# A change to a kernel

A Trainium2 kernel in Tile. Each change is traced through the code before it is run; then its result is given, and at the end why.

## The inputs

From the reference program:

~~~python
D_MODEL = 2048
BATCH = 1
SEQ = 1024
DEPTH = 1
GRID_W = 64
CTX_LEN = 256
N_MOD = 6
ATT_HEADS = 8
ATT_HEAD_DIM = 64
ATT_V_DIM = 2 * ATT_HEAD_DIM
QK_WIDTH = ATT_HEADS * 2 * ATT_HEAD_DIM
ATT_WIDTH = ATT_HEADS * ATT_V_DIM
Q_BLOCK = 128
ROPE_BASE = 10000.0
AXIS_ROT = ATT_HEAD_DIM // 2
POOL_WINDOWS = (2, 4, 8, 16)
POOL_GROUPS = len(POOL_WINDOWS)
POOL_WIDTH = D_MODEL // 4
POOL_GROUP_DIM = POOL_WIDTH // POOL_GROUPS
CONV_WIDTH = D_MODEL // 4
CONV_K = 3
MIX_WIDTH = ATT_WIDTH + POOL_WIDTH + CONV_WIDTH
IN_WIDTH = 2 * QK_WIDTH + ATT_WIDTH + POOL_WIDTH + 3 * CONV_WIDTH
SPLIT_POINTS = (QK_WIDTH, 2 * QK_WIDTH, 2 * QK_WIDTH + ATT_WIDTH,
                2 * QK_WIDTH + ATT_WIDTH + POOL_WIDTH,
                2 * QK_WIDTH + ATT_WIDTH + POOL_WIDTH + CONV_WIDTH,
                2 * QK_WIDTH + ATT_WIDTH + POOL_WIDTH + 2 * CONV_WIDTH)
N_EXPERTS = 16
EXPERT_FF = 1024
CAP_FACTOR = 2
EPS = 1e-6
kernel_name = 'hybrid_parallel_group_dit_block'
def setup_inputs(seed: int = 0) -> dict:
    key = jax.random.key(seed)
    ks = jax.random.split(key, 24)
    nrm = lambda k, s: jax.random.normal(k, s, jnp.float32)
    D, L = D_MODEL, DEPTH
    return {
        'x': nrm(ks[0], (BATCH, SEQ, D)),
        'c': nrm(ks[1], (BATCH, D)),
        'ctx': nrm(ks[2], (BATCH, CTX_LEN, D)),
        'c_ctx': nrm(ks[3], (D,)),
        'w_ada': nrm(ks[4], (L, D, N_MOD * D)) * (0.5 * D ** -0.5),
        'b_ada': nrm(ks[5], (L, N_MOD * D)) * 0.02,
        'norm1_g': 1.0 + 0.02 * nrm(ks[6], (L, D)),
        'norm2_g': 1.0 + 0.02 * nrm(ks[7], (L, D)),
        'w_in': nrm(ks[8], (L, D, IN_WIDTH)) * D ** -0.5,
        'w_out': nrm(ks[9], (L, MIX_WIDTH, D)) * MIX_WIDTH ** -0.5,
        'lambda_q1': 0.1 * nrm(ks[10], (L, ATT_HEAD_DIM)),
        'lambda_k1': 0.1 * nrm(ks[11], (L, ATT_HEAD_DIM)),
        'lambda_q2': 0.1 * nrm(ks[12], (L, ATT_HEAD_DIM)),
        'lambda_k2': 0.1 * nrm(ks[13], (L, ATT_HEAD_DIM)),
        'subln_g': 1.0 + 0.02 * nrm(ks[14], (L, ATT_V_DIM)),
        'pool_w': nrm(ks[15], (L, POOL_GROUPS, POOL_GROUP_DIM, POOL_GROUP_DIM)) * POOL_GROUP_DIM ** -0.5,
        'pool_scale': 1.0 + 0.1 * nrm(ks[16], (L, POOL_WIDTH)),
        'conv_w': nrm(ks[17], (L, CONV_K, CONV_WIDTH)) * CONV_K ** -0.5,
        'w_router': nrm(ks[18], (L, D, N_EXPERTS)) * D ** -0.5,
        'w_gate': nrm(ks[19], (L, N_EXPERTS, D, EXPERT_FF)) * D ** -0.5,
        'w_up': nrm(ks[20], (L, N_EXPERTS, D, EXPERT_FF)) * D ** -0.5,
        'w_down': nrm(ks[21], (L, N_EXPERTS, EXPERT_FF, D)) * EXPERT_FF ** -0.5,
        'final_g': 1.0 + 0.02 * nrm(ks[22], (D,)),
    }
def setup_inputs(seed=0):
    import zlib
    import numpy as np
    out = dict(_drawn_inputs(seed))
    spreads = {}
    factors = {'norm1_g': 6.595,
     'norm2_g': 28.19,
     'lambda_q1': 200.0,
     'lambda_k1': 2.9,
     'lambda_q2': 47.152,
     'lambda_k2': 25.696,
     'subln_g': 174.259,
     'pool_scale': 22.465,
     'final_g': 22.914,
     'ctx': 2.851,
     'c_ctx': 4.211}
    for name, (base, spread) in spreads.items():
        noise = np.random.default_rng([zlib.crc32(name.encode()), seed]).standard_normal(out[name].shape)
        drawn = base * np.exp(spread * noise) if base else spread * noise
        out[name] = __import__('jax').numpy.asarray(drawn.astype(out[name].dtype))
    for name, factor in factors.items():
        out[name] = (out[name] * factor).astype(out[name].dtype)
    return out
~~~

## The kernel

This version passes the check below. Parts that the changes do not touch are left out, as marked.

~~~python
from contextlib import ExitStack
import numpy as np
import concourse.bass as bass
import concourse.tile as tile
from concourse import mybir
from concourse._compat import with_exitstack
F32 = mybir.dt.float32
F32R = mybir.dt.float32r
BF16 = mybir.dt.bfloat16
I32 = mybir.dt.int32
U32 = mybir.dt.uint32
AF = mybir.ActivationFunctionType
ALU = mybir.AluOpType
AX = mybir.AxisListType.X
PSUM = bass.MemoryType.PSUM
DRAM = bass.MemoryType.DRAM
P = 128
D = 2048
KT = D // P
SEQ = 1024
CTX = 256
NKEY = CTX + SEQ
NA = 768
QB = 256
NQB = SEQ // QB
HEADS = 8
# ... lines 27 to 90 left out
def shape_consts():
# ... lines 92 to 102 left out
    t = np.arange(SEQ)
    row, col = (t // 64).astype(np.float32), (t % 64).astype(np.float32)
# ... lines 105 to 108 left out
    sinT = np.concatenate([-s, s, -s, s], axis=0)
    rope = np.stack([cosT, sinT]).astype(np.float32)
    inv_cnt = np.zeros((4, SEQ), np.float32)
    for g, w in enumerate(POOL_WINDOWS):
        lo = np.clip(t - w // 2, 0, SEQ)
        hi = np.clip(t + w - w // 2, 0, SEQ)
        inv_cnt[g] = np.float32(1.0) / (hi - lo).astype(np.float32)
    return np.ascontiguousarray(cst), rope, inv_cnt
def bcast(ap, n=P):
    return bass.AP(tensor=ap.tensor, offset=ap.offset, ap=[[0, n]] + [list(a) for a in ap.ap])
def raw(ap):
    return ap.bitcast(F32)
class Pools:
    def __init__(self, tc):
        self.tc = tc
        self.open = {}
    def __call__(self, name, bufs=1, side=None, space=None):
        kw = {}
        if side:
            kw["side"] = side
        if space is not None:
            kw["space"] = space
        if space is not DRAM:
            kw["reuse_waits"] = "tile"
        g = self.tc.tile_pool(name=name, bufs=bufs, **kw)
        p = g.__enter__()
        self.open[name] = g
        return p
    def close(self, *names):
        for n in names:
            self.open.pop(n).__exit__(None, None, None)
    def close_all(self):
        for n in list(self.open)[::-1]:
            self.close(n)
def nosync(tc, later, earlier):
    if earlier is not None:
        tc.add_manual_dep(later.ins, earlier.ins.name,
                          mybir.DependencyInfo(mybir.DependencyClass.NoSync, mybir.DependencyReason.DATA),
                          reason="accumulation groups of one bank in order")
def block_kernel(tc, I, out, dbg=None):
    nc = tc.nc
    pe, act, dve, gp, sp = nc.tensor, nc.scalar, nc.vector, nc.gpsimd, nc.sync
    mk = Pools(tc)
    dbg = dbg or {}
    def mm(o, l, r, start=True, stop=True):
# ... lines 154 to 160 stand in the diff
    zS = [dr.tile([P, SEQ], F32, name=f"zS{g}") for g in range(4)]
    mixS = [dr.tile([HEADS, P, QB], F32, name=f"mixS{b}") for b in range(NQB)]
    mixP = [dr.tile([P, 2, 8, QB], F32R, name=f"mixP{b}") for b in range(NQB)]
    sclS = [dr.tile([HEADS * 2, P], F32, name=f"sclS{b}") for b in range(NQB)]
    rowS = dr.tile([48, P], F32, name="rowS")
    acc = dr.tile([SEQ, D], F32, name="acc")
    h2S = dr.tile([SEQ, D], F32, name="h2S")
    cp = mk("const", side="left")
    cst = cp.tile([P, 291], F32, name="cst")
    sp.dma_start(cst, I["cst"])
    ident, sel2, sel16, onec, mhalf = cst[:, 0:128], cst[:, 128:130], cst[:, 130:146], cst[:, 146:147], cst[:, 147:163]
    anti = cst[:, 163:291]
    hC = mk("hC", bufs=8, side="left")
    wA = mk("wA", bufs=1, side="left")
    adap = mk("adap", bufs=2, side="left")
    xc_pool = mk("xc", bufs=1, side="left")
    adump = mk("adump", bufs=1, side="left")
    ada2 = [mk("ada2", bufs=T["ada2"], side="left")]
    vecs = adump.tile([P, 512], F32, name="vecs", tag="ada_s")
    va, vb, lam_in = vecs[:, 0:128], vecs[:, 128:256], vecs[:, 256:512].rearrange("p (j n) -> p j n", j=4)
    gp.dma_start(vb[0:16], I["c"].rearrange("o (r c) -> (o r) c", c=P))
    gp.dma_start(vb[16:32], I["c_ctx"].rearrange("(r c) -> r c", c=P))
    gp.dma_start(va[0:96], I["b_ada"].rearrange("o (r c) -> (o r) c", c=P))
    gp.dma_start(va[96:112], I["norm1_g"].rearrange("o (r c) -> (o r) c", c=P))
    act.dma_start(va[112:128], I["norm2_g"].rearrange("o (r c) -> (o r) c", c=P))
    act.dma_start(vb[32:33], I["subln_g"])
    act.dma_start(vb[33:37], I["pool_scale"].rearrange("o (r c) -> (o r) c", c=P))
    act.dma_start(vb[37:49], I["conv_w"].rearrange("o k (r c) -> (o k r) c", c=P))
    act.dma_start(vb[49:65], I["final_g"].rearrange("(r c) -> r c", c=P))
    for j, n in enumerate(("lambda_q1", "lambda_k1", "lambda_q2", "lambda_k2")):
        gp.dma_start(lam_in[:, j], bcast(I[n][0]))
    colA = cp.tile([P, P], F32, name="colA")
    colB = cp.tile([P, 65], F32, name="colB")
    b_col = colA[:, 0:96]
    g1_col = colA[:, 96:112]
    g2_col = colA[:, 112:128]
    sg_col = colB[:, 32:33]
    psc_col = colB[:, 33:37]
    cw_col = colB[:, 37:49]
    fg_col = colB[:, 49:65]
    st = cp.tile([P, KT, 32], F32, name="st")
    neglam = cp.tile([P, 1], F32, name="neglam")
    mods = cp.tile([P, 6, KT], F32, name="mods")
    modc = cp.tile([P, 2, KT], F32, name="modc")
    a_x = cp.tile([P, KT], F32, name="a_x")
    a_c = cp.tile([P, KT], F32, name="a_c")
    s0C, ssC = (st[:, i:i + 2].rearrange("p k (a h q) -> p (k a) h q", a=2, h=HEADS) for i in (0, 2))
# ... lines 208 to 214 left out
    pada = mk("pada", bufs=1, side="right", space=PSUM)
    pga = mk("pga", bufs=2, side="right", space=PSUM)
# ... lines 217 to 236 left out
    def ada_block(m, j):
        pm = pada.tile([P, 512], F32, name="ada_ps", tag="ada")
        for hb in range(2):
            c0 = m * D + j * 512 + hb * 256
            for u in range(4):
# ... lines 242 to 244 left out
                sp.dma_start(wt, w_ada[u * 512:(u + 1) * 512, c0:c0 + 256].rearrange("(k p) n -> p k n", p=P))
                for g in range(4):
                    mm(pm[32 * g:32 * g + 32, hb * 256:hb * 256 + 256], st[:, 4 * u + g, :], wt[:, g, :],
                       start=(u == 0), stop=(u == 3))
        sb = adump.tile([P, 512], F32, name="ada_s", tag="ada_s")
        act.copy(sb, pm)
        pc = pada.tile([P, 512], F32, name="ada_pc", tag="ada")
        for q in range(4):
            mm(pc[:, 2 * q:2 * q + 2], sb[:, q * P:(q + 1) * P], sel2)
        v = pc[:, 0:8].rearrange("p (q s) -> p s q", s=2)
        ks = slice(4 * j, 4 * j + 4)
        bc = b_col[:, m * KT + 4 * j:m * KT + 4 * j + 4]
        dve.tensor_tensor(mods[:, m, ks], v[:, 0, :], bc, op=ALU.add)
        dve.tensor_tensor(modc[:, m, ks], v[:, 1, :], bc, op=ALU.add)
        dve.scalar_tensor_tensor(a_x[:, ks], mods[:, 1, ks], 1.0, g1_col[:, ks], op0=ALU.add, op1=ALU.mult)
        dve.scalar_tensor_tensor(a_c[:, ks], modc[:, 1, ks], 1.0, g1_col[:, ks], op0=ALU.add, op1=ALU.mult)
    def weighted_rows(wap, c0, cols):
        accs = [p.tile([P, 1024], F32, name="ada_a", tag="ada_a", bufs=1) for _, _, p, _ in cols]
        for k in range(KT):
            wt = wt_pools[ada_n[0] % len(wt_pools)].tile([P, 1024], F32, name="ada_w", tag="ada_w")
            ada_n[0] += 1
            sp.dma_start(wt, wap[k * P:(k + 1) * P, c0:c0 + 1024])
            for (col, eng, _, _), a in zip(cols, accs):
# ... lines 268 to 276 left out
        for (_, _, _, dst), a in zip(cols, accs):
# ... lines 278 to 282 left out
    def ada_late(m, j):
        ks = slice(8 * j, 8 * j + 8)
        yield from weighted_rows(w_ada, m * D + j * 1024, [(lambda k: st[:, k, 0:1], dve, ev, mods[:, m, ks])])
        dve.tensor_tensor(mods[:, m, ks], mods[:, m, ks], b_col[:, m * KT + 8 * j:m * KT + 8 * j + 8], op=ALU.add)
    def ada_shift(j):
        ks = slice(8 * j, 8 * j + 8)
        yield from weighted_rows(w_ada, j * 1024, [(lambda k: st[:, k, 0:1], dve, ev, mods[:, 0, ks]),
                                                   (lambda k: st[:, k, 1:2], gp, adx, modc[:, 0, ks])])
        for m in (mods, modc):
            dve.tensor_tensor(m[:, 0, ks], m[:, 0, ks], b_col[:, ks], op=ALU.add)
    def bias_late():
        yield from weighted_rows(w_in, OFF_P, [(lambda k: mods[:, 0, k:k + 1], dve, ev, bias_pg)])
    hA = mk("hA", bufs=1, side="right")
# ... lines 296 to 302 left out
    def rms_stats(xt, j, dump):
# ... lines 304 to 309 left out
        gp.tensor_tensor(rst[:, j:j + 1], ssq[:, j:j + 1], mhalf[:, 0:1], op=ALU.pow)
    def input_tile(i):
        src = I["x"][0, i * P:(i + 1) * P] if i < 6 else I["ctx"][0, (i - 6) * P:(i - 5) * P]
        xt = [hC.tile([P, 1024], F32, name="xt", tag="hc") for _ in range(2)]
# ... lines 314 to 319 left out
        gp.tensor_tensor(rst[:, i:i + 1], ssq[:, i:i + 1], mhalf[:, 0:1], op=ALU.pow)
        for hf in range(2):
            dve.tensor_scalar(xt[hf], xt[hf], rst[:, i:i + 1], None, op0=ALU.mult)
        for g in range(4):
# ... lines 324 to 327 left out
            if i < 6:
                for q in range(2):
                    eng = act.copy if q % 2 == 0 else dve.tensor_copy
                    eng(xT2[2 * g + q][:, :, i * P:(i + 1) * P],
                        t[:, 2 * q * P:2 * (q + 1) * P].rearrange("p (k n) -> p k n", n=P))
            else:
                eng = act.copy if g % 2 == 0 else dve.tensor_copy
# ... lines 335 to 356 left out
    def shift_columns():
        sh = ev.tile([P, 2, 512], F32R, name="sh", tag="e_hl", bufs=1)[:, 0, 0:4 * KT].rearrange("p (k f) -> p k f", f=4)
        for i, m in enumerate((mods, modc)):
            act.copy(sh[:, :, i], m[:, 0])
            dve.tensor_tensor(sh[:, :, 2 + i], m[:, 0], raw(sh[:, :, i]), op=ALU.subtract)
        for k in range(KT):
            gp.tensor_copy(hx[k][0][:, NA:NA + 4], raw(sh[:, k]))
    last_w = [None]
    def w_unit(wap, k0, c0, n, pool, rbufs, sbufs, lo_eng):
        nk = 1024 // n
        r = pool.tile([P, nk, n], F32, name="w_raw", tag="w_raw", bufs=rbufs)
        last_w[0] = sp.dma_start(r, wap[k0 * P:(k0 + nk) * P, c0:c0 + n].rearrange("(k p) n -> p k n", p=P))
        s = pool.tile([P, 2, nk, n], F32R, name="w_split", tag="w_split", bufs=sbufs)
        act.copy(s[:, 0], r)
        lo_eng.tensor_tensor(s[:, 1], r, raw(s[:, 0]), op=ALU.subtract)
        return s
    class ChunkA:
# ... lines 374 to 379 left out
        def step(self, k):
# ... lines 381 to 386 left out
            for wl, hh, hcx, ns, first, last in ((0, hi, ch, 4, True, False), (0, lo, cl, 0, False, False), (1, hi, ch, 2, False, True)):
                w = s[:, wl, k % 8, :]
                n = 256 + (ns if self.shift else 0)
                mm(self.x1, w, hh[:, 0:512], **fl(first, last))
                mm(self.x2[:, 0:n], w, hh[:, 512:512 + n], **fl(first, last))
                if self.with_ctx:
                    mm(self.c, w, hcx[:, k % 4, :], **fl(first, last))
# ... lines 394 to 412 left out
    ev = mk("ev", bufs=1, side="left")
    adx = mk("adx", bufs=1, side="left")
    cosA = ev.tile([P, NA], F32, name="cosA")
    sinA = ev.tile([P, NA], F32, name="sinA")
    sp.dma_start(cosA, I["rope"][0, :, 0:NA])
    sp.dma_start(sinA, I["rope"][1, :, 0:NA])
    def hl_store(src, n, scale, dst, pool, bufs, key=None, bias=None, tag="e_hl"):
        p = pool.tile([P, 2, 512], F32R, name=tag, tag=tag, bufs=bufs)
        if bias is not None:
            act.activation(p[:, 0, :n], src, AF.Identity, bias=bias)
            dve.scalar_tensor_tensor(p[:, 1, :n], src, bias, raw(p[:, 0, :n]), op0=ALU.add, op1=ALU.subtract)
        else:
            act.activation(p[:, 0, :n], src, AF.Copy, scale=scale)
            if isinstance(scale, float) and scale == 1.0:
                dve.tensor_tensor(p[:, 1, :n], src, raw(p[:, 0, :n]), op=ALU.subtract)
            else:
                dve.scalar_tensor_tensor(p[:, 1, :n], src, scale, raw(p[:, 0, :n]), op0=ALU.mult, op1=ALU.subtract)
        step = P // len(dst)
        for i, d in enumerate(dst):
            sp.dma_start(raw(d), raw(p[i * step:(i + 1) * step, :, :n]))
        written.add(key)
    def evac(ps, n, pool, bias=None):
        r = pool.tile([P, 512], F32, name="e_raw", tag="e_raw", bufs=2 if pool is ev else 3)
        if bias is None:
            act.copy(r[:, :n], ps)
        else:
            act.activation(r[:, :n], ps, AF.Identity, bias=bias)
        return r
    def rope_start(ps, n, pool, bias=None):
        r = evac(ps, n, pool, bias)
        sw = pool.tile([P, 512], F32, name="e_sw", tag="e_sw", bufs=2)
        for b in range(4):
            act.copy(sw[32 * b:32 * b + 32, :n], r[32 * (b ^ 1):32 * (b ^ 1) + 32, :n])
        return r, sw
    def rope_end(r, sw, n, cos, sin, scale, dst, pool, bufs, key=None):
        dve.tensor_tensor(r[:, :n], r[:, :n], cos, op=ALU.mult)
        gp.tensor_tensor(sw[:, :n], sw[:, :n], sin, op=ALU.mult)
        dve.tensor_tensor(r[:, :n], r[:, :n], sw[:, :n], op=ALU.add)
        hl_store(r[:, :n], n, scale, dst, pool, bufs, key)
    later = []
    written = set()
    def run_later(keep=0):
        while len(later) > keep:
            later.pop(0)()
    def evac_k(h, ps, n, tok0, cos, sin, bias):
# ... lines 458 to 464 stand in the diff
    def evac_v(h, ps, n, key0, bias):
        r = evac(ps, n, ev, bias)
        t = tr_bank("trV")
        for q in range(n // P):
            pe.transpose(t[:, q * P:(q + 1) * P], r[:, q * P:(q + 1) * P], ident)
        hl_store(t[:, :n], n, 1.0, [vS[h][:, :, key0:key0 + n]], ev, 1)
    def evac_plain(ps, n, dst, pool):
        sp.dma_start(dst, evac(ps, n, pool)[:, :n])
    def finish_k(c, h):
        bx, bc = c.biases()
        evac_k(h, c.x1, 512, 0, cosA[:, 0:512], sinA[:, 0:512], bx)
        evac_k(h, c.x2[:, 0:256], 256, 512, cosA[:, 512:NA], sinA[:, 512:NA], bx)
        hl_store(c.c, CTX, 1.0, [kS[h][:, :, 0:CTX]], ev, 1, bias=bc)
    def finish_v(c, h):
        bx, bc = c.biases()
        evac_v(h, c.c, CTX, 0, bc)
        evac_v(h, c.x1, 512, CTX, bx)
        evac_v(h, c.x2[:, 0:256], 256, CTX + 512, bx)
    def finish_plain(c, dst):
        evac_plain(c.x1, 512, dst[:, 0:512], ev)
        evac_plain(c.x2[:, 0:256], 256, dst[:, 512:NA], ev)
    def run_chunk(*args):
        c = ChunkA(*args)
        for k in range(KT):
            c.step(k)
        run_later()
        return c
    rows_left = [ada_shift(0), ada_shift(1), bias_late()] + [ada_late(m, j) for m in (2, 3, 4, 5) for j in range(2)]
    rows_now = []
    def next_rows(start=True):
        if rows_now:
            for _ in rows_now.pop():
                pass
        if start and rows_left:
            rows_now.append(rows_left.pop(0))
            next(rows_now[0])
    for g in range(2):
        finish_plain(first[g], pS[g])
    next_rows()
    for n, (g, off, dst) in enumerate([(2, OFF_P, pS), (3, OFF_P, pS)] + [(g, OFF_GB, gbS) for g in range(4)]):
        finish_plain(run_chunk(off + g * P, False, False), dst[g])
        if n == T["sh1"]:
            next_rows()
        if n == T["sh2"]:
            next_rows(False)
            shift_columns()
            next_rows()
    for h in range(HEADS):
# ... lines 513 to 518 left out
    for h in range(HEADS):
        finish_v(run_chunk(OFF_V + h * P, True), h)
        if h % 2:
            if h == HEADS - 1:
# ... lines 523 to 528 left out
    def prep_b():
        for j in range(4):
            hb.append((hc_tile(f"hbh{j}"), hc_tile(f"hbl{j}")))
        for i in range(2):
            xt = xb_pool.tile([P, D], F32, name="xt_b", tag="xn")
            sp.dma_start(xt, I["x"][0, NA + i * P:NA + (i + 1) * P])
            dump = [xb_pool.tile([P, D // 4], BF16, name="dump_b", tag="dump") for _ in range(4)]
            rms_stats(xt, 8 + i, dump)
            dve.tensor_scalar(xt, xt, rst[:, 8 + i:9 + i], None, op0=ALU.mult)
            cs = slice(i * P, (i + 1) * P)
            for j in range(4):
                t = tr_bank("trb")
                for q in range(4):
                    k = 4 * j + q
                    pe.transpose(t[:, q * P:(q + 1) * P], xt[:, k * P:(k + 1) * P], ident)
                hi, lo = hb[j]
                for q in range(4):
                    k = 4 * j + q
                    tq = t[:, q * P:(q + 1) * P]
                    act.activation(hi[:, q, cs], tq, AF.Identity, bias=mods[:, 0, k:k + 1], scale=a_x[:, k:k + 1])
                    sc = xb_pool.tile([P, P], F32, name="xb_t", tag="xb_t", bufs=2)
                    dve.tensor_scalar(sc, tq, a_x[:, k:k + 1], mods[:, 0, k:k + 1], op0=ALU.mult, op1=ALU.add)
                    dve.tensor_tensor(lo[:, q, cs], sc, raw(hi[:, q, cs]), op=ALU.subtract)
    for h in range(HEADS):
        c = run_chunk(OFF_Q + h * P)
        bx, _ = c.biases()
        evac_q(h, c.x1, 512, 0, cosA[:, 0:512], sinA[:, 0:512], bx)
        evac_q(h, c.x2[:, 0:256], 256, 512, cosA[:, 512:NA], sinA[:, 512:NA], bx)
        if h % 2:
            next_rows()
        if h == 1:
            prep_b()
    for g in range(4):
        c = run_chunk(OFF_GC + g * P)
        bx, _ = c.biases()
        gcr = xb_pool.tile([P, NA], F32, name="gcr", tag="gcr")
        act.activation(gcr[:, 0:512], c.x1, AF.Identity, bias=bx)
        act.activation(gcr[:, 512:NA], c.x2[:, 0:256], AF.Identity, bias=bx)
        c = run_chunk(OFF_X + g * P)
        bx, _ = c.biases()
        dve.scalar_tensor_tensor(gcr[:, 0:512], c.x1, bx, gcr[:, 0:512], op0=ALU.add, op1=ALU.mult)
        dve.scalar_tensor_tensor(gcr[:, 512:NA], c.x2[:, 0:256], bx, gcr[:, 512:NA], op0=ALU.add, op1=ALU.mult)
        sp.dma_start(zS[g][:, 0:NA], gcr)
    while rows_left or rows_now:
        next_rows()
    run_later()
    dve.scalar_tensor_tensor(mods[:, 4], mods[:, 4], 1.0, g2_col, op0=ALU.add, op1=ALU.mult)
    t = tr_bank("trm")
    pe.transpose(t[0:48, 0:P], mods[:, 2:5].rearrange("p m k -> p (m k)"), ident)
    mrow = xb_pool.tile([P, D], F32, name="mrow", tag="xn")[0:48, 0:P]
    act.copy(mrow, t[0:48, 0:P])
    sp.dma_start(rowS, mrow)
    mk.close("xb", "ev", "adap", "hA", "pga", "pada")
    wB = mk("wB", bufs=1, side="left")
    evB = mk("evB", bufs=1, side="left")
    pgm = mk("pgm", bufs=1, side="left", space=PSUM)
# ... lines 585 to 591 stand in the diff
    wtp = mk("wtp", bufs=1, side="right")
    wring = wtp.ring(24 * 1024)
    asm = mk("asm", bufs=2, side="right")
    jobs, unit_list, unit_tiles = [], [], {}
    pos = {"job": 0, "unit": 0, "tick": 0, "gen": None, "half": 0, "pool": None}
    due = []
    LOOK = T["look"]
    def add_job(gen, units, *args):
        jobs.append(lambda: gen(*args))
        unit_list.extend(units)
    def next_unit():
        i = pos["unit"]
        pos["unit"] += 1
        for j in range(i, min(i + LOOK, len(unit_list))):
            if j not in unit_tiles:
                unit_tiles[j] = w_unit(*unit_list[j], (wA, wB)[j // 2 % 2], 2, 2, dve if j < T["wdve"] else gp)
        return unit_tiles.pop(i)
    def features(parts, finish, hook):
        half = pos["half"]
        pos["half"] = 1 - half
        o = gm[:, half * QB:(half + 1) * QB]
        n = 0
        for u in range(2):
            s = next_unit()
            for kk in range(8):
                hi, lo = parts[2 * u + kk // 4]
                for wl, hh in ((0, hi), (0, lo), (1, hi)):
                    mm(o, s[:, wl, kk, :], hh[:, kk % 4, :], start=(n == 0), stop=(n == 3 * KT - 1))
                    n += 1
                if hook and kk % 4 == 3:
                    hook()
                yield
        finish(o)
    def tokens(b, c, hook):
        out_start(b, c)
        o = (pos["pool"].tile([P, 512], F32, name="gm2", tag="gm2") if pos["pool"] else gm).rearrange("p (q n) -> p q n", q=2)
        n = 0
        for j in MIX_ORDER:
            s = next_unit()
            for kk in range(4):
                n += 1
                hi, lo = mix_parts[b][j]
                for qt in range(2):
                    t = slice(qt * P, (qt + 1) * P)
                    mm(o[:, qt], hi[:, kk, t], s[:, 0, kk, :], start=(n == 1 and qt == 0), stop=False)
                    mm(o[:, qt], hi[:, kk, t], s[:, 1, kk, :], start=False, stop=False)
                    mm(o[:, qt], lo[:, kk, t], s[:, 0, kk, :], start=False, stop=(n == KT))
# ... lines 639 to 652 left out
    def after(n, f, kind="b"):
# ... lines 654 to 676 left out
        def tile(self, shape, dt, name, tag, bufs):
            return evB.tile([P, 2, QB] if len(shape) == 3 else [P, QB], dt, name=name, tag=tag, bufs=bufs)
    evb = EvB()
    NB = SEQ - NA
    def b_k(h, ps):
        r, sw = rope_start(ps, NB, evb)
        after(T["a_rope"], lambda: rope_end(r, sw, NB, cosB, sinB, 1.0, [kS[h][:, :, CTX + NA:NKEY]], evb, T["ehl"], ("k", h)))
    def b_v(h, ps):
        r = evac(ps, NB, evb)
        def rest():
# ... lines 687 to 689 left out
            hl_store(t[:, :NB], NB, 1.0, [vS[h][:, :, CTX + NA:NKEY]], evb, T["ehl"], ("v", h))
# ... lines 691 to 694 left out
    def b_p(g, ps):
        evac_plain(ps, NB, pS[g][:, NA:SEQ], evb)
        written.add(("p", g))
    def b_gb(g, ps):
        evac_plain(ps, NB, gbS[g][:, NA:SEQ], evb)
        written.add(("gb", g))
    gcr_b = {}
    def b_gc(g, ps):
        gcr_b[g] = evB.tile([P, QB], F32, name="gcrb", tag="gcrb")
        act.copy(gcr_b[g], ps)
    def b_x(g, ps):
        r = gcr_b.pop(g)
        dve.tensor_tensor(r, r, ps, op=ALU.mult)
        sp.dma_start(zS[g][:, NA:SEQ], r)
# ... lines 709 to 714 left out
    def pool_load(g, b):
        assert ("p", g) in written
        t0 = b * QB
        x = evB.tile([P, WP], F32, name="pl_x", tag="pl_x", bufs=T["plx"])
        a, e = max(t0 - HALO, 0), min(t0 + QB + HALO, SEQ)
        if a > t0 - HALO:
            gp.memset(x[:, 0:HALO], 0.0)
        if e < t0 + QB + HALO:
            gp.memset(x[:, WP - HALO:WP], 0.0)
        sp.dma_start(x[:, a - t0 + HALO:e - t0 + HALO], pS[g][:, a:e])
        biased = x[:, a - t0 + HALO:min(e, NA) - t0 + HALO]
        act.activation(biased, biased, AF.Identity, bias=bias_pg[:, g:g + 1])
        cn = evB.tile([P, QB], F32, name="pl_c", tag="pl_c", bufs=T["plc"])
        sp.dma_start(cn, bcast(I["inv_cnt"][g, t0:t0 + QB]))
        return lambda: pool_block(g, b, x, cn)
    def pool_block(g, b, x, cn):
        w = POOL_WINDOWS[g]
        y = evB.tile([P, WP], F32, name="pl_y", tag="pl_y", bufs=3)
        gp.tensor_tensor(y[:, 1:WP], x[:, 0:WP - 1], x[:, 1:WP], op=ALU.add)
        lo, hi, sh = 1, WP, 1
        while 2 * sh < w:
            y2 = evB.tile([P, WP], F32, name="pl_y", tag="pl_y", bufs=3)
            gp.tensor_tensor(y2[:, lo + sh:hi - sh], y[:, lo:hi - 2 * sh], y[:, lo + 2 * sh:hi], op=ALU.add)
            lo, hi, sh, y = lo + sh, hi - sh, 2 * sh, y2
        m = y[:, HALO:HALO + QB]
        gp.tensor_tensor(m, m, cn, op=ALU.mult)
        gp.tensor_tensor(m, m, x[:, HALO:HALO + QB], op=ALU.subtract)
        def rest():
            t = tr_bank("trp")
            mm(t[:, 0:QB], pw[:, g], m)
            hl_store(t[:, 0:QB], QB, psc_col[:, g:g + 1], [mixP[b][:, :, g, :]], evb, T["mhl"], ("m", b, g), tag="m_hl")
        after(T["a_pool"], rest)
    def conv_load(g, b):
        assert ("gb", g) in written
        t0 = b * QB
        W = QB + 2
        z = evB.tile([P, W], F32, name="cv_z", tag="pl_x", bufs=T["plx"])
        a, e = max(t0 - 1, 0), min(t0 + QB + 1, SEQ)
        if a > t0 - 1:
            gp.memset(z[:, 0:1], 0.0)
        if e < t0 + QB + 1:
            gp.memset(z[:, W - 1:W], 0.0)
        sp.dma_start(z[:, a - t0 + 1:e - t0 + 1], zS[g][:, a:e])
        gb = evB.tile([P, QB], F32, name="cv_b", tag="pl_c", bufs=T["plc"])
        sp.dma_start(gb, gbS[g][:, t0:t0 + QB])
        return lambda: conv_block(g, b, z, gb)
    def conv_block(g, b, z, gb):
        y = evB.tile([P, QB], F32, name="e_out", tag="e_out", bufs=T["eo"])
        act.activation(y, z[:, 0:QB], AF.Copy, scale=cw_col[:, g:g + 1])
        dve.scalar_tensor_tensor(y, z[:, 1:1 + QB], cw_col[:, 4 + g:5 + g], y, op0=ALU.mult, op1=ALU.add)
        dve.scalar_tensor_tensor(y, z[:, 2:2 + QB], cw_col[:, 8 + g:9 + g], y, op0=ALU.mult, op1=ALU.add)
        if b < 3:
            dve.scalar_tensor_tensor(y, gb, bias_pg[:, 4 + g:5 + g], y, op0=ALU.add, op1=ALU.mult)
# ... lines 768 to 774 stand in the diff
    turns += [(h, 3) for h in range(HEADS) if h != 6]
    steps = [(h, b, qt) for h, b in turns for qt in range(2)]
    NS = len(steps)
    visit = []
# ... lines 779 to 790 stand in the diff
        gp.dma_start(t, vS[v[0]][:, l].rearrange("p (k e) -> p k e", e=P))
        V_[v, l] = t
# ... lines 793 to 811 stand in the diff
            r = dve.tensor_reduce(nm, s, axis=AX, op=ALU.max, negate=True)
            if T["nsy"]:
                nosync(tc, r, last_stt[0])
            e = ep.tile([P, NKEY], F32, name=f"e{m}", tag=f"e{m}", bufs=(T["e0b"], 4 - T["e0b"])[m])
            ssum = s0C[:, b, h, qt:qt + 1] if m == 0 else asm.tile([P, 1], F32, name="s1", tag="s1")
            act.activation(e, s, AF.Exp, bias=nm, scale=1.0, accum_out=ssum)
            E_[i, m] = (e, ssum)
    def combine(i):
        h, b, qt = steps[i]
        (e0, s0), (e1, s1) = E_[i, 0], E_.pop((i, 1))
        cf = asm.tile([P, 1], F32, name="cf", tag="cf")
        dve.reciprocal(cf, s1)
        dve.tensor_scalar(cf, cf, s0, neglam, op0=ALU.mult, op1=ALU.mult)
        dve.tensor_scalar(cf, cf, 2.0 ** 100, -(2.0 ** 100), op0=ALU.min, op1=ALU.max)
        for lo, hi in ((0, T["csplit"]), (T["csplit"], NKEY)):
            if hi > lo:
                last_stt[0] = dve.scalar_tensor_tensor(e0[:, lo:hi], e1[:, lo:hi], cf, e0[:, lo:hi], op0=ALU.mult, op1=ALU.add)
    def turn(i, gi):
        h, b, qt = steps[i]
        if qt == 0 and gi == 0:
            W_[h, b] = [[wring.tile([P, e - a, QB], F32R, name=f"wt{x}") for x in "hl"] for a, e in GROUPS]
        a, e = GROUPS[gi]
        e0 = E_[i, 0][0]
        t = tr_bank("trw")
        for k in range(a, e):
            pe.transpose(t[:, (k - a) * P:(k - a + 1) * P], e0[:, k * P:(k + 1) * P], ident)
        tv = t[:, 0:(e - a) * P].rearrange("p (k n) -> p k n", n=P)
        hi, lo = (w[:, :, qt * P:(qt + 1) * P] for w in W_[h, b][gi])
        act.copy(hi, tv)
        dve.tensor_tensor(lo, tv, raw(hi), op=ALU.subtract)
    def value(i):
        h, b, qt = steps[i]
        wt = W_.pop((h, b))
        vh, vl = V_[visit[i], 0], V_[visit[i], 1]
        o = tr_bank("av")[:, 0:QB]
        n = 0
        for gi, (a, e) in enumerate(GROUPS):
            for k in range(a, e):
                hi, lo = wt[gi][0][:, k - a, :], wt[gi][1][:, k - a, :]
                for vv, ww in ((vh, hi), (vh, lo), (vl, hi)):
                    mm(o, vv[:, k, :], ww, start=(n == 0), stop=(n == 29))
                    n += 1
        at = asm.tile([P, QB], F32, name="at", tag="at")
        dve.tensor_scalar(at, o, 2.0 ** 77, -(2.0 ** 77), op0=ALU.min, op1=ALU.max)
        sp.dma_start(mixS[b][h], at)
        def rest():
# ... lines 858 to 860 left out
            for qt in range(2):
                act.activation(asm.tile([P, P], BF16, name="sq", tag="sq"), t[:, qt * P:(qt + 1) * P], AF.Square,
# ... lines 863 to 866 left out
        last = heads_done[b] == HEADS
# ... lines 868 to 876 left out
    def norm_scales(b):
        sm = cp.tile([P, 5, 16], F32, name="nsm", tag="nsm")
        ss, r0, msk, v, rs = (sm[:, i] for i in range(5))
        def scales():
# ... lines 881 to 886 left out
            gp.tensor_tensor(rs, v, mhalf, op=ALU.pow)
            after(T["a_n1" if b else "z_n1"], rows, "n")
        def rows():
            dve.tensor_tensor(rs, rs, msk, op=ALU.mult)
            dve.tensor_tensor(rs, rs, r0, op=ALU.mult)
            after(T["a_n2"], turned, "n")
        def turned():
# ... lines 894 to 916 left out
    def split_mix(b, j):
        hi, lo = hc_tile(f"mxh{b}_{j}"), hc_tile(f"mxl{b}_{j}")
        if j >= 2:
            assert all(("m", b, g) in written for g in range(4 * j - 8, 4 * j - 4))
            gp.dma_start(hi, mixP[b][:, 0, 4 * j - 8:4 * j - 4, :])
            gp.dma_start(lo, mixP[b][:, 1, 4 * j - 8:4 * j - 4, :])
        else:
# ... lines 924 to 927 left out
            act.copy(hi, r)
# ... lines 929 to 933 left out
    def out_start(b, c):
        rows = I["x"][0, b * QB:(b + 1) * QB].rearrange("(q p) n -> p q n", p=P)
# ... lines 936 to 943 left out
        if b == 3 and c == 0:
            x1t[b] = pm["ln"].tile([P, 2, D], F32, name="x1", tag="x1q")
            sp.dma_start(x1t[b], rows)
            ln3_start()
        elif b < 3:
            x1t[b, c] = pm["mxp"].tile([P, 2, QB], F32, name="x1", tag="x1", bufs=2)
            sp.dma_start(x1t[b, c], rows[:, :, c * QB:(c + 1) * QB])
    def out_finish(b, c, ps):
        cols = slice(c * QB, (c + 1) * QB)
        y = pm["mxp"].tile([P, 2, QB], F32, name="oy", tag="oy", bufs=2)
        for qt in range(2):
            dve.tensor_tensor(y[:, qt], ps[:, qt], gate[0], op=ALU.mult)
        x1 = x1t[b][:, :, cols] if b == 3 else x1t.pop((b, c))
        dve.tensor_tensor(x1, x1, y, op=ALU.add)
        dst = acc[b * QB:(b + 1) * QB].rearrange("(q p) n -> p q n", p=P)
        if b < 3:
            sp.dma_start(dst[:, :, cols], x1)
        elif c % 4 == 3:
            cols = slice((c - 3) * QB, (c + 1) * QB)
            sp.dma_start(dst[:, :, cols], x1t[b][:, :, cols])
        if b == 3:
            ln3_part(2 * c + 1)
        if c == D // QB - 1:
            rows_done.add(b)
    def job_b(f, off, i, hook=None):
        add_job(features, [(w_in, k, off + i * P, P) for k in (0, 8)], hb, lambda ps: f(i, ps), hook)
    kv_jobs = [[(b_k, OFF_K, h), (b_v, OFF_V, h)] for h in range(HEADS)]
    pcj = [[(b_p, OFF_P, g), (b_gb, OFF_GB, g), (b_gc, OFF_GC, g), (b_x, OFF_X, g)] for g in range(4)]
    pc = sum(pcj, [])
    qj = [(b_q, OFF_Q, h) for h, b in turns if b == 3]
    seq = kv_jobs[0] + kv_jobs[1]
    seq += kv_jobs[2] + kv_jobs[3] + pc[0:5]
    seq += kv_jobs[4] + kv_jobs[5] + pc[5:10]
    seq += kv_jobs[6] + kv_jobs[7] + pc[10:16]
    seq += qj
    for n, (f, off, i) in enumerate(seq):
        job_b(f, off, i, mix_hook(0, 2) if n == len(seq) - 1 else None)
    for b in range(NQB):
        for c in range(D // QB):
            add_job(tokens, [(w_out, 4 * j, c * QB, QB) for j in MIX_ORDER], b, c,
                    mix_hook(b + 1) if c == D // QB - 1 and b < NQB - 1 else None)
    FIRST = T["first"]
    RATE = [T["r0"] if i % 2 == 0 else T["r1"] for i in range(NS - T["nlate"])]
    RATE += [T["q0"] if i % 2 == 0 else T["q1"] for i in range(NS - T["nlate"], NS)]
    if True:
        fill(T["f0"])
        sp.dma_start(cosB, I["rope"][0, :, NA:SEQ])
        sp.dma_start(sinB, I["rope"][1, :, NA:SEQ])
# ... lines 992 to 1000 stand in the diff
        LEAD = T["lead"]
        for i in range(1, LEAD + 1):
            if steps[i][2] == 0:
                load_q(*steps[i][:2])
        for i in range(LEAD):
            score(i)
            fill(T["f3"])
            combine(i)
        want = [0.0]
        waiting = None
        for i in range(NS):
            h, b, qt = steps[i]
            owed = RATE[i]
            def part(x):
                want[0] += owed * x
                n = max(int(want[0]), 0)
                want[0] -= fill(n, True)
            nxt = i + LEAD if i + LEAD < NS else None
            nn = i + LEAD + 1 if i + LEAD + 1 < NS else None
            if nn and steps[nn][2] == 0:
# ... lines 1021 to 1035 stand in the diff
                        if visit[waiting] != visit[i]:
                            load_v(visit[i], 1)
                        waiting = None
                    if i + 2 < NS and visit[i + 2] != visit[i]:
                        load_v(visit[i + 2], 0)
                elif op[0] == "T":
                    turn(i, int(op[1]))
                elif op == "C" and nxt:
                    combine(nxt)
            E_.pop((i, 0))
            if qt == 1:
                waiting = i
        value(waiting)
        run_all()
    mk.close("asm", "wtp", "ep", "qsp", "vsp", "ksp", "psc")
    ln = mk("ln", bufs=1, side="right")
    pl = mk("pl", bufs=1, side="right", space=PSUM)
    pos["pool"] = mk("pg2", bufs=2, side="right", space=PSUM)
    tk = mk("tk", bufs=1, side="right")
    lnx = mk("lnx", bufs=1, side="right")
    G2 = ln.tile([P, D], F32, name="G2")
    S2 = ln.tile([P, D], F32, name="S2")
    sp.dma_start(S2, bcast(rowf[1]))
    sp.dma_start(G2, bcast(rowf[2]))
    wr = ln.tile([P, KT, 32], F32, name="wr")
    dve.memset(wr, 0.0)
    sp.dma_start(wr[:, :, 0:NE], I["w_router"][0].rearrange("(k p) e -> p k e", p=P))
    affT = tk.tile([NE, SEQ], F32, name="affT")
    vals = [tk.tile([NE, CAP], F32, name=f"vals{i}") for i in range(2)]
    idxf = [tk.tile([NE, CAP], F32, name=f"idxf{i}") for i in range(2)]
    idxu = tk.tile([NE, CAP], U32, name="idxu")
    ones = lnx.tile([P, P], F32, name="ones")
    dve.memset(ones, 1.0)
    sw_ = lnx.tile([P, KT, NE], F32, name="sw_")
    for k in range(KT):
        dve.tensor_scalar(sw_[:, k], wr[:, k, 0:NE], mods[:, 3, k:k + 1], None, op0=ALU.mult)
        dve.tensor_scalar(wr[:, k, 0:NE], wr[:, k, 0:NE], mods[:, 4, k:k + 1], None, op0=ALU.mult)
    sws = lnx.tile([P, NE], F32, name="sws")
    dve.tensor_reduce(sws, sw_.rearrange("p k e -> p e k"), axis=AX, op=ALU.add)
    t = pl.tile([P, 512], F32, name="rls", tag="rl", bufs=1)
    mm(t[:, 0:NE], ones, sws)
    S2W = ln.tile([P, NE], F32, name="S2W")
    dve.tensor_copy(S2W, t[:, 0:NE])
    def router_mm(rl, k, xT):
        mm(rl[32 * (k % 4):32 * (k % 4) + 32], wr[:, k, :], xT, start=(k < 4), stop=(k >= KT - 4))
    last_exp = [None]
    def affinity(b, rl):
        lg = ln.tile([P, QB], F32, name="lg", tag="lg", bufs=1)
        act.copy(lg, rl[:, 0:QB])
        r2 = pl.tile([P, 2, NE], F32, name="rl2", tag="rl", bufs=1)
        for qt in range(2):
            mm(r2[:, qt], lg[:, qt * P:(qt + 1) * P], sel16)
        sm = ln.tile([P, 2, NE], F32, name="rsm", tag="rsm", bufs=2)
        sc_ = ln.tile([P, 6], F32, name="rsc", tag="rsc", bufs=2)
        for qt in range(2):
# ... lines 1091 to 1093 left out
        for qt in range(2):
# ... lines 1095 to 1098 left out
        for qt in range(2):
# ... lines 1100 to 1102 left out
    def ln2(b):
        rl = pl.tile([P, 512], F32, name="rl", tag="rl", bufs=1)
        for qt in range(2):
            j = 10 + 2 * b + qt
            rows = slice(b * QB + qt * P, b * QB + (qt + 1) * P)
            x1 = lnx.tile([P, D], F32, name="x1r", tag="x1", bufs=2)
            sp.dma_start(x1, acc[rows])
# ... lines 1110 to 1114 left out
            sp.dma_start(h2S[rows], h2)
            for g in range(4):
# ... lines 1117 to 1120 left out
                eng = act.copy if g % 2 == 0 else dve.tensor_copy
# ... lines 1122 to 1127 left out
        for qt in range(2):
            xg3.append(ln.tile([P, D], F32, name="xg3", tag="xg3", bufs=2))
        ss3.append(ln.tile([P, 2, 8], F32, name="ss3"))
    def ln3_part(f):
        c = slice((f - 1) * P, (f + 1) * P)
        for qt in range(2):
# ... lines 1134 to 1137 left out
        def rest():
# ... lines 1139 to 1143 left out
            act.copy(xT.rearrange("p i n -> p (i n)"), t.rearrange("p i q n -> p (i q n)"))
# ... lines 1145 to 1147 left out
    def ln3_end():
        dve.tensor_reduce(ssq[:, 16:18], ss3[0], axis=AX, op=ALU.add)
        dve.tensor_scalar(ssq[:, 16:18], ssq[:, 16:18], 1.0 / D, EPS, op0=ALU.mult, op1=ALU.add)
        gp.tensor_tensor(rst[:, 16:18], ssq[:, 16:18], mhalf[:, 0:2], op=ALU.pow)
        affinity(3, gm)
        for qt in range(2):
            for half in range(2):
                h = xg3[qt][:, half * 1024:(half + 1) * 1024]
                nosync(tc, act.activation(h, h, AF.Copy, scale=rst[:, 16 + qt:17 + qt]), last_exp[0])
                gp.tensor_tensor(h, h, S2[:, half * 1024:(half + 1) * 1024], op=ALU.add)
# ... lines 1158 to 1188 left out
    er0 = mk("er0", bufs=3, side="right")
    units = []
    for e in range(NE):
# ... lines 1192 to 1194 left out
        for half in range(2):
            for k in range(4):
                units.append((e, "d", (half, k)))
    def unit_src(u):
        e, kind, k = u
        if kind == "d":
            half, kk = k
            return I["w_down"][0, e, kk * 256:(kk + 1) * 256, half * 1024:(half + 1) * 1024]
# ... lines 1203 to 1210 left out
    for n, _ in enumerate(top(0, 0, NA)):
# ... lines 1212 to 1221 left out
    def split(i, kk, early=None):
        if i < len(units) and (i, kk) not in splits:
# ... lines 1224 to 1226 left out
            c = act.copy(s[:, 0], r)
# ... lines 1228 to 1230 left out
            lo = (gp if on_gp else dve).tensor_tensor(s[:, 1], r, raw(s[:, 0]), op=ALU.subtract)
# ... lines 1232 to 1243 left out
    for _ in top(1, NA, SEQ):
# ... lines 1245 to 1253 left out
    mm(t[:, 0:2 * NE], anti, lst[:, 2 * NE:4 * NE])
# ... lines 1255 to 1272 left out
    pm["er1"] = mk("er1", bufs=3, side="right")
    ex = mk("ex", bufs=1, side="right")
# ... lines 1275 to 1277 left out
    def gather(e):
        xg = ex.tile([P, D], F32, name="xg", tag="xg", bufs=1)
        ins = gp.indirect_dma_start(out=xg, out_offset=None, in_=h2S,
                                    in_offset=bass.IndirectOffsetOnAxis(ap=idxT[:, e:e + 1], axis=0))
        return xg, ins
    def transpose_split(x, n, hi, lo):
        for g in range(n // 4):
# ... lines 1285 to 1289 left out
            act.copy(hi[:, 4 * g:4 * g + 4], tv)
# ... lines 1291 to 1301 left out
    for i in range(PRE, PRE + 3):
        fetch(i, gp, xg[0][1])
# ... lines 1304 to 1313 left out
    def on_rows(dst, col):
        for g in range(4):
            t = pet.tile([P, 512], F32, name="tre", tag="tr")
            for q in range(4):
                dg = ex.tile([P, P], F32, name="dg", tag="dg", bufs=2)
                gp.tensor_scalar(dg, ident, col[:, 4 * g + q:4 * g + q + 1], 1.0, op0=ALU.mult, op1=ALU.mult)
                mm(t[:, q * P:(q + 1) * P], ones, dg)
            act.copy(dst[:, g * 512:(g + 1) * 512], t)
    M5 = ex.tile([P, D], F32, name="M5")
    on_rows(M5, mods[:, 5])
    for e in range(NE):
        xh, xl = xnext
        gu = [pgu.tile([P, 1024], F32, name=f"gu{i}", tag=f"gu{i}") for i in range(2)]
        for k2 in range(KT // 2):
# ... lines 1328 to 1334 left out
            for w in range(2):
                for kk in range(2):
                    k = 2 * k2 + kk
                    s = half_unit(ui, kk)
                    for lhs, wl, first, last in ((xh, 0, True, False), (xh, 1, False, False), (xl, 0, False, True)):
                        for c in range(2):
                            mm(gu[w][:, c * 512:(c + 1) * 512], lhs[:, k, :], s[:, wl, c * 512:(c + 1) * 512],
# ... lines 1342 to 1353 left out
        if last:
            xr = er.tile([P, D], F32, name="xr", tag="er")
            gp.indirect_dma_start(out=xr, out_offset=None, in_=acc,
                                  in_offset=bass.IndirectOffsetOnAxis(ap=idxT[:, e:e + 1], axis=0))
        for half in range(2):
            dn = pdn.tile([P, 1024], F32, name="dn", tag="dn")
            for k2 in range(4):
                if last:
                    for i in range(NQB * 2):
                        if T["fin"][i] == 8 + 4 * half + k2:
                            final_tile(i)
                for kk in range(2):
                    k = 2 * k2 + kk
                    s = half_unit(ui, kk)
                    for lhs, wl, first, fin in ((hh, 0, True, False), (hh, 1, False, False), (hl, 0, False, True)):
                        for c in range(2):
                            mm(dn[:, c * 512:(c + 1) * 512], lhs[:, k, :], s[:, wl, c * 512:(c + 1) * 512],
                               start=(k == 0 and first), stop=(k == NFT - 1 and fin))
                ui += 1
            hsl = slice(half * 1024, (half + 1) * 1024)
# ... lines 1374 to 1376 left out
        if not last:
            gp.indirect_dma_start(out=acc, out_offset=bass.IndirectOffsetOnAxis(ap=idxT[:, e:e + 1], axis=0),
                                  in_=y, in_offset=None, compute_op=ALU.add)
        else:
            final_rows(y, 8)
            gp.indirect_dma_start(out=out, out_offset=bass.IndirectOffsetOnAxis(ap=idxT[:, e:e + 1], axis=0),
                                  in_=y, in_offset=None)
    if "h2" in dbg:
# ... lines 1385 to 1388 left out
        for h in range(HEADS):
            sp.dma_start(dbg["k"][h], raw(kS[h]))
            sp.dma_start(dbg["v"][h], raw(vS[h]))
            sp.dma_start(dbg["q"][h], raw(qS[h]))
# ... lines 1393 to 1396 left out
def kernel(**inputs):
# ... lines 1398 to 1404 left out
    out = nc.dram_tensor("out_0", (SEQ, D), F32, kind="ExternalOutput").ap()
# ... lines 1406 to 1408 left out
    return np.asarray(r.results[0]["out_0"]).reshape(1, SEQ, D)
~~~

## The check

Each version is built for the chip and then run in the instruction-level simulator with its race detector on. The run must end, and the outputs must be finite and agree with the reference within bounds. A version can fail by a data race, a semaphore race, a deadlock, NaN or inf, wrong values, a read of memory that it has not written, or a refusal by the build. The simulator fills memory that was never written with NaN and refuses most reads of bytes that still belong to an earlier tile. Tile gives a tile its slot at its first write; tiles of one tag take their slots in the order in which the code first writes them, while other ready work may be reordered; a deadlock over slots is found when the kernel is built. The race detector takes semaphore waits and drains, with what follows from them, as order. Queue order serves between TensorE's matmuls and transposes, except in the row-tile case below; on another engine it does not order a compute instruction's write after an earlier compute instruction's read, whatever the distance. It also counts as data races, when nothing orders them, two engines on one PSUM bank and 32-partition quadrant, reads included; two matmuls from different row tiles of one tiling mode into one bank and quadrant; and two Pool instructions in which different Q7 cores both read or both write the same 16 partitions, the cores being counted from each operand's start partition. A wait on an engine's compute instruction covers its earlier compute instructions. Most reads of SBUF or PSUM bytes last written under another tensor's name are refused, padding included.

## Change 1, to the kernel above

~~~diff
--- before.py
+++ after.py
@@ -154,7 +154,7 @@
         return pe.matmul(o, l, r, start=start, stop=stop, skip_group_check=True)
     dr = mk("dram", space=DRAM)
     kS = [dr.tile([P, 2, NKEY], F32R, name=f"kS{h}") for h in range(HEADS)]
-    qS = [dr.tile([2, P // 2, 2, SEQ], F32R, name=f"qS{h}") for h in range(HEADS)]
+    qS = [dr.tile([P, 2, SEQ], F32R, name=f"qS{h}") for h in range(HEADS)]
     vS = [dr.tile([P, 2, NKEY], F32R, name=f"vS{h}") for h in range(HEADS)]
     pS = [dr.tile([P, SEQ], F32, name=f"pS{g}") for g in range(4)]
     gbS = [dr.tile([P, SEQ], F32, name=f"gbS{g}") for g in range(4)]
@@ -458,7 +458,7 @@
         r, sw = rope_start(ps, n, ev, bias)
         later.append(lambda: rope_end(r, sw, n, cos, sin, 1.0, [kS[h][:, :, CTX + tok0:CTX + tok0 + n]], ev, 1))
     def q_rows(h, t0, n):
-        return [qS[h][:, :, m, t0:t0 + n].rearrange("l d n -> d l n") for m in range(2)]
+        return [qS[h][:, :, t0:t0 + n]]
     def evac_q(h, ps, n, tok0, cos, sin, bias):
         r, sw = rope_start(ps, n, ev, bias)
         later.append(lambda: rope_end(r, sw, n, cos, sin, 0.125, q_rows(h, tok0, n), ev, 1))
@@ -585,7 +585,7 @@
     gm = pgm.tile([P, 512], F32, name="gm")
     psc = mk("psc", bufs=1, side="right", space=PSUM)
     sc = psc.tile([P, 2 * NKEY], F32, name="sc")
-    ksp = mk("ksp", bufs=3, side="right")
+    ksp = mk("ksp", bufs=2, side="right")
     vsp = mk("vsp", bufs=1, side="right")
     qsp = mk("qsp", bufs=2, side="right")
     ep = mk("ep", bufs=2, side="right")
@@ -768,7 +768,9 @@
         else:
             gp.tensor_tensor(y, y, gb, op=ALU.mult)
         hl_store(y, QB, 1.0, [mixP[b][:, :, 4 + g, :]], evb, T["mhl"], ("m", b, 4 + g), tag="m_hl")
-    CH = ((0, 1024, 1280), (1, 0, 256), (0, 0, 512), (0, 512, 1024), (1, 256, 768), (1, 768, 1280))
+    CH = (((1024, 1280), (0, 512), (512, 1024)), ((256, 768), (768, 1280), (0, 256)))
+    PAIRED = sorted((sum(b - a for a, b in CH[m][:c]) * 3 + n * (CH[m][c][1] - CH[m][c][0]), m, c, n)
+                    for m in range(2) for c in range(3) for n in range(3))
     GROUPS = ((0, 4), (4, 8), (8, 10))
     turns = [(h, b) for h in range(HEADS - 2) for b in range(3)]
     turns += [(6, 0), (7, 0), (7, 1), (7, 2), (6, 1), (6, 2), (6, 3)]
@@ -779,12 +781,10 @@
     for h, b, qt in steps:
         visit.append((h, len(visit)) if not visit or visit[-1][0] != h else visit[-1])
     K_, V_, Q_, E_, W_ = {}, {}, {}, {}, {}
-    def load_k(v, m):
+    def load_k(v):
         assert ("k", v[0]) in written
-        k = ksp.tile([P, 2, NKEY], F32R, name="ks", tag="ks")
-        for half in range(2):
-            gp.dma_start(k[64 * half:64 * half + 64], kS[v[0]][64 * m:64 * m + 64])
-        K_[v, m] = k
+        K_[v] = ksp.tile([P, 2, NKEY], F32R, name="ks", tag="ks")
+        gp.dma_start(K_[v], kS[v[0]])
     def load_v(v, l):
         assert ("v", v[0]) in written
         t = vsp.tile([P, NKEY // P, P], F32R, name="vh" if l == 0 else "vl", tag=f"v{l}", bufs=2 - l)
@@ -793,19 +793,19 @@
     def load_q(h, b):
         assert b < 3 or ("q", h) in written
         q = qsp.tile([P, 2, QB], F32R, name="qs", tag="qs")
-        gp.dma_start(q, qS[h][:, :, :, b * QB:(b + 1) * QB].rearrange("l d m n -> (l d) m n"))
+        gp.dma_start(q, qS[h][:, :, b * QB:(b + 1) * QB])
         Q_[h, b] = q
     last_stt = [None]
     heads_done = [0] * NQB
     def score(i):
         h, b, qt = steps[i]
         q = Q_[h, b]
-        for m, c0, c1 in CH:
-            o = sc[:, m * NKEY + c0:m * NKEY + c1]
-            k = K_[visit[i], m]
-            lq = q[:, m, qt * P:(qt + 1) * P]
-            mm(o, lq, k[:, 0, c0:c1], stop=False)
-            mm(o, lq, k[:, 1, c0:c1], start=False)
+        k = K_[visit[i]]
+        for _, m, c, n in PAIRED:
+            c0, c1 = CH[m][c]
+            rows = slice(64 * m, 64 * m + 64)
+            mm(sc[:, m * NKEY + c0:m * NKEY + c1], q[rows, n // 2, qt * P:(qt + 1) * P], k[rows, n % 2, c0:c1],
+               start=(n == 0), stop=(n == 2))
         for m in range(2):
             s = sc[:, m * NKEY:(m + 1) * NKEY]
             nm = asm.tile([P, 1], F32, name="nm", tag=f"nm{m}")
@@ -992,9 +992,8 @@
         sp.dma_start(pw, I["pool_w"][0].rearrange("g c d -> c g d"))
         fill(FIRST - T["f0"])
         run_all()
-        load_k(visit[0], 0)
+        load_k(visit[0])
         load_q(*steps[0][:2])
-        load_k(visit[0], 1)
         load_v(visit[0], 0)
         load_v(visit[0], 1)
         fill(T["first2"])
@@ -1021,15 +1020,13 @@
                 load_q(*steps[nn][:2])
             new2 = nn and visit[nn] != visit[nn - 1]
             if new2:
-                load_k(visit[nn], 0)
+                load_k(visit[nn])
             late = i >= NS - T["nlate"]
             for op in T[("late" if late else "even") if qt == 0 else ("lato" if late else "odd")]:
                 if isinstance(op, float):
                     part(op)
                 elif op == "S" and nxt:
                     score(nxt)
-                    if new2:
-                        load_k(visit[nn], 1)
                 elif op == "V":
                     if waiting is not None:
                         value(waiting)
~~~

### Trace

1. Hunks in order.
- `qS` goes from [2, 64, 2, SEQ] to [128, 2, SEQ]: DRAM layout only, same bytes.
- `q_rows` returns one destination, `qS[h][:, :, t0:t0 + n]`, instead of two.
- `ksp` goes from 3 slots to 2, tag `ks`.
- `CH` is regrouped per map m; `PAIRED` is new and orders 18 matmuls.
- `load_k(v)` loads all of `kS[h]` in one DMA, key `K_[v]`.
- `load_q` reads `qS[h][:, :, b*QB:(b+1)*QB]`.
- `score` issues 64-row matmuls from `q[rows]`, `k[rows]` into PSUM tile `sc`.
- The prologue and the main loop drop the second `load_k`.

2. Writers and readers of `qS`. In `hl_store`, `step = P // len(dst)` is now 128, so one DMA moves `p[0:128, :, :n]` to [128, 2, n]. The shapes agree. Partition d holds feature d; index 0 is hi, index 1 is lo. Phase A writes tokens 0:512 and 512:768. `load_q` for b<3 reads at most 512:768, all written. For b=3, `b_q` is left out; only its guard `("q", h) in written` is printed. No gap appears in the printed lines.

3. Arithmetic. For map m, `rows` is 64m:64m+64. n=0 gives q index 0, k index 0 (hi·hi, start). n=1 gives q index 0, k index 1 (hi·lo). n=2 gives q index 1, k index 0 (lo·hi, stop). The old code stacked hi and lo of q over 128 rows against a doubled k, so it also had lo·lo. The new form keeps three terms, the pattern `((0, hi), (0, lo), (1, hi))` of `features`. The dropped term is a product of two rounding residues. Both operands start at partition 0 or both at 64, which is the legal pairing for a row tile. Map 0 runs on row tile 0, map 1 on row tile 64.

4. Banks of `sc`. It has 2560 fp32 columns, five banks of 512. `psc` holds only this tile, padded to banks, and the old chunks fit banks from column 0.
- m0 c0: 1024:1280, bank 2, lower half.
- m0 c1: 0:512, bank 0.
- m0 c2: 512:1024, bank 1.
- m1 c0: 1280+256=1536:2048, bank 3.
- m1 c1: 2048:2560, bank 4.
- m1 c2: 1280:1536, bank 2, upper half.
No matmul crosses a bank. The output has 128 partitions (128 q columns), so all four quadrants are written. Bank 2 is written by both maps.

5. Order of `PAIRED`. The key is 3 × (widths before c) + n × width.
- m0: c0 at 0, 256, 512; c1 at 768, 1280, 1792; c2 at 2304, 2816, 3328.
- m1: c0 at 0, 512, 1024; c1 at 1536, 2048, 2560; c2 at 3072, 3328, 3584.
Sorted, as map/bank: 0/2, 1/3, 0/2, 0/2, 1/3, 0/0, 1/3, 0/0, 1/4, 0/0, 1/4, 0/1, 1/4, 0/1, 1/2, 0/1, 1/2, 1/2. That is 18, each group in order n=0,1,2.

6. Written-bits. Does one start clear another open group? Bank 2's m0 group stops at position 4; the m1 group starts at position 15. That start clears bits, not data, so columns 1024:1280 keep their sums. Every other bank holds one group. The sums are right if the matmuls land in issue order.

7. Row tiles on bank 2. Positions 1, 3, 4 write bank 2 from row tile 0 with K=64. Positions 15, 17, 18 write the same bank and quadrants from row tile 64, also K=64, the same tiling mode. What orders them? The columns 1024:1280 and 1280:1536 are disjoint, so no data dependency joins them. The Trainium skill, "PSUM — Partial Sum Buffer", states that different row tiles may not use one bank at once, that software must synchronise them, and that a different address in the same bank and quadrant still collides. Tile gives two TensorE instructions on one bank queue order only, and here both regions lie in one tile, `sc`. The check does not accept queue order across row tiles. Ten matmuls of distance are not a wait.

8. Could a wait at position 15 cover position 4 indirectly? It would need another engine that waited on position 4 or later. The readers of `sc` are `dve.tensor_reduce(nm, s, ...)` and the `AF.Exp` activation; both come after all 18 in program order, and the m0 reduce needs position 16. In the first call, `score(0)`, position 15 depends on the `q` and `k` DMAs and on nothing that read `sc` before. Those DMAs depend on stores from before the score. `score` has no `nosync`, drain or manual dependency between the two groups, and a `nosync` edge would add no semaphore. The body of `mm` is printed and adds no wait. In the old code all twelve matmuls used 128 rows, one row tile, so queue order sufficed there. Positions 4 and 15 are therefore unordered on the first `score`: a data race on bank 2.

9. Across trips. Position 1 of score(i+1) writes bank 2 from row tile 0 after position 18 of score(i) from row tile 64. It must wait for the readers of `sc` in trip i that touch bank 2, and the m1 reduce waited on position 18. That pair is ordered.

10. Slots of `ks`. There is one tile per visit and two slots. `load_k(visit[nn])` at step i, nn = i+LEAD+1, takes the slot of the visit two back. All scores of that visit were traced earlier, since the scores traced so far reach nn−2 and every visit has at least two steps. The shortest visits, such as (7,3) at the end, have two. The slot is released without a cycle in the printed lines. `T["lead"]` is left out. SBUF shrinks by 10 KiB per partition.

11. Removed instructions. The second `load_k` carried only the wait of map 1's matmuls on their k tile; the single DMA now feeds both maps, and `kS[h]` is whole under the `("k", h)` guard.

12. Weighing. Layout, terms, written-bits and slots close. No printed line breaks a build rule; whether the builder restricts float32r operands on 64 rows is not shown, and the Trainium skill does not say. The pair in steps 7 and 8 is unordered on every schedule and occurs at the first `score`, before any output value is compared. The forecast is a data race: matmuls from row tiles 0 and 64 into bank 2 of `sc`.

Verdict before the run: it fails with a data race (chance of passing: 12 in 100).

### Result

The version failed with a data race.

~~~text
PsumBankConflict: PSUM bank conflict (core 0): PE WRITE(sc_7921) and the earlier PE WRITE(sc_7921) both use PSUM bank 5, partitions 0-31, and nothing orders them: the earlier instruction is PE instruction #5280 and engine PE is only synchronized with PE instructions through #5229. PSUM collision: two Tensor Engine matmuls from different row tiles (stationary operands at SBUF partitions 0 and 64, tiling mode 64x128) write the same PSUM bank quadrant (partitions 0-127 and 0-127) without ordering. The PE array runs different row tiles of one tiling mode concurrently; on trn2 this is NRT error 1004 (PSUM_COLLISION) at 4 or more fp32 columns per matmul and silently wrong sums at 1-2 columns.
Prior Instruction I-8205 :  PE Matmult out=[dt.float32@sc_7921_set+1024:[[2560, 128], [1, 256]]] in=[dt.float32r@ks_8194_set+1024:[[2560, 64], [1, 256]], dt.float32r@qs_8196_set+256:[[512, 64], [1, 128]]] start_tensor_calc=False stop_tensor_calc=True tile_size=(64, 128) tile_position=(0, 0) 
Current Instruction I-8216 :  PE Matmult out=[dt.float32@sc_7921_set+1280:[[2560, 128], [1, 256]]] in=[dt.float32r@ks_8194_set+163840:[[2560, 64], [1, 256]], dt.float32r@qs_8196_set+32768:[[512, 64], [1, 128]]] start_tensor_calc=True stop_tensor_calc=False tile_size=(64, 128) tile_position=(64, 0) 
~~~

## Trying a fix

Steps 7 and 8 found it. I-8205 is position 4 (`sc` column 1024, rows 0, stop); I-8216 is position 15 (column 1280, rows 64, start). PSUM bank 5 is bank 2 of `sc`. A repair must make PE wait between them; map 0's reduce can supply that.

~~~diff
--- before.py
+++ after.py
@@ -770,5 +770,5 @@
         hl_store(y, QB, 1.0, [mixP[b][:, :, 4 + g, :]], evb, T["mhl"], ("m", b, 4 + g), tag="m_hl")
     CH = (((1024, 1280), (0, 512), (512, 1024)), ((256, 768), (768, 1280), (0, 256)))
-    PAIRED = sorted((sum(b - a for a, b in CH[m][:c]) * 3 + n * (CH[m][c][1] - CH[m][c][0]), m, c, n)
+    PAIRED = sorted(((m + c == 3, sum(b - a for a, b in CH[m][:c]) * 3 + n * (CH[m][c][1] - CH[m][c][0])), m, c, n)
                     for m in range(2) for c in range(3) for n in range(3))
     GROUPS = ((0, 4), (4, 8), (8, 10))
@@ -802,5 +802,13 @@
         q = Q_[h, b]
         k = K_[visit[i]]
+        nms = []
+        def peak(m):
+            nms.append(asm.tile([P, 1], F32, name="nm", tag=f"nm{m}"))
+            r = dve.tensor_reduce(nms[m], sc[:, m * NKEY:(m + 1) * NKEY], axis=AX, op=ALU.max, negate=True)
+            if T["nsy"]:
+                nosync(tc, r, last_stt[0])
         for _, m, c, n in PAIRED:
+            if (m, c, n) == (1, 2, 0):
+                peak(0)
             c0, c1 = CH[m][c]
             rows = slice(64 * m, 64 * m + 64)
@@ -809,8 +817,7 @@
         for m in range(2):
             s = sc[:, m * NKEY:(m + 1) * NKEY]
-            nm = asm.tile([P, 1], F32, name="nm", tag=f"nm{m}")
-            r = dve.tensor_reduce(nm, s, axis=AX, op=ALU.max, negate=True)
-            if T["nsy"]:
-                nosync(tc, r, last_stt[0])
+            if m == 1:
+                peak(1)
+            nm = nms[m]
             e = ep.tile([P, NKEY], F32, name=f"e{m}", tag=f"e{m}", bufs=(T["e0b"], 4 - T["e0b"])[m])
             ssum = s0C[:, b, h, qt:qt + 1] if m == 0 else asm.tile([P, 1], F32, name="s1", tag="s1")
~~~

All nine map 0 matmuls and six of map 1 now precede map 0's reduce. That reduce reads bank 2, so Tile should make the last three matmuls wait for it, although their columns are disjoint. Fifteen matmuls stay mixed across row tiles. The new edge runs forward in program order, so a deadlock is unlikely; no space is added. The remaining risk is a later fault that the first message hid, in a left-out line or the output bounds. Chance of passing: 83 in 100.

The patched version passed the check.

The pass confirms that the wait through map 0's reduce orders the two row tiles; the version was not run on a chip. The patch cures the fault. The order is wider than the bank needs: map 1's last chunk now follows all nine map 0 matmuls and the whole reduce, though only three of those matmuls write that bank. Given up is the mixing of its three matmuls with map 0's. That a repair must make PE wait was too strict: a layout that keeps the two maps out of one bank would also remove the pair, though whether PSUM has a further bank free for it rests on left-out lines.

## Why change 1 failed

The rule that decides is printed in the check: queue order does not order two matmuls from different row tiles of one tiling mode into one bank and quadrant. The original kernel shared this bank between the maps too, but its 128-row matmuls used one row tile, where queue order serves.

Harm on a chip is unsettled (not run). The Trainium skill, "PSUM — Partial Sum Buffer", requires software synchronisation between row tiles and reports error 1004. However, "TensorE: Matmul & The Clock Gate" states that matmuls start and end in program order, and in the failing version five matmuls on each row tile lie between this pair.

The trace in hindsight. The forecast was right. Steps 7 and 8 decided it, on the bank map of step 4 and the order of step 5; these hold.

The result settles two doubts: the build accepted 64-row float32r operands (step 12), and columns 1024:1280 and 1280:1536 share one bank, which step 4 inferred. The message does not name the trip; `score(0)` is likely. Step 2 rested on the left-out `b_q` and step 10 on the left-out `T["lead"]`. The patched version keeps the layout, the three terms and the two `ks` slots and passes, so what those two steps conclude is borne out in the simulator. The order of step 5 is the failing version's: the patch moves map 1's last chunk behind all of map 0.

To carry over. When a change splits full-height matmuls into row tiles, map every output chunk to its PSUM bank and look for a bank and quadrant written from two row tiles of one tiling mode. Each such pair needs an order made by semaphore waits or drains, or else separate banks or quadrants, one row tile or different tiling modes, even when the columns are disjoint and other matmuls lie between.
